# A change to a kernel

A Trainium2 kernel in Tile. Each change is traced through the code before it is run; then its result is given, and at the end why.

## The inputs

From the reference program:

~~~python
D_MODEL = 1024
BATCH = 1
SEQ = 512
DEPTH = 1
CHUNK = 64
Q_BLOCK = 128
DA_HEADS = 4
DA_HEAD_DIM = 64
DA_WIDTH = DA_HEADS * 2 * DA_HEAD_DIM
SB_HEADS = 8
SB_HEAD_DIM = 64
SB_WIDTH = SB_HEADS * SB_HEAD_DIM
MIX_WIDTH = DA_WIDTH + SB_WIDTH
IN_WIDTH = 3 * DA_WIDTH + 3 * SB_WIDTH
REL_BUCKETS = 32
REL_MAX_DIST = 128
N_GROUPS = 4
EXPERTS_PER_GROUP = 8
N_EXPERTS = N_GROUPS * EXPERTS_PER_GROUP
TOP_K = 2
EXPERT_HIDDEN = 512
MOE_BLOCK = 256
EPS = 1e-6
CTX_LEN = 256
GRID_W = 64
FOURIER_GROUPS = 4
FOURIER_GROUP_DIM = 128
FOURIER_WIDTH = FOURIER_GROUPS * FOURIER_GROUP_DIM
MLA_HEADS = 8
QK_NOPE_DIM = 64
QK_ROPE_DIM = 32
V_HEAD_DIM = 64
Q_LORA_RANK = 256
KV_LORA_RANK = 128
MIX_WIDTH_2 = FOURIER_WIDTH + MLA_HEADS * V_HEAD_DIM
KV_COL = FOURIER_WIDTH + Q_LORA_RANK
IN_WIDTH_2 = FOURIER_WIDTH + Q_LORA_RANK + KV_LORA_RANK + QK_ROPE_DIM
D_FF = -(-8 * D_MODEL // (3 * 256)) * 256
ROPE_BASE = 10000.0
NORM_EPS = 1e-6
_drawn_inputs = setup_inputs
def setup_inputs(seed=0):
    out = dict(first_inputs(seed))
    for name, value in second_inputs(seed + 1).items():
        if name != "x":
            out[name + "_2"] = value
    return out
def setup_inputs(seed=0):
    import zlib
    import numpy as np
    out = dict(_drawn_inputs(seed))
    spreads = {}
    factors = {'qn_g': 2.677,
     'kn_g': 3.153,
     'lam_q1': 62.068,
     'sb_out_g': 2.824,
     'b_router_g': 53.608,
     'b_router_e': 6.544,
     'ctx_2': 3.155,
     'g_q_a_2': 8.0,
     'g_kv_a_2': 2.978,
     'lam_k2': 2.77,
     'subln_g': 4.071,
     'g_ffn': 2.86,
     'b_ada_2': 3.83,
     'g_post_mix_2': 4.877,
     'g_pre_ffn_2': 3.261,
     'g_post_ffn_2': 4.54}
    for name, (base, spread) in spreads.items():
        noise = np.random.default_rng([zlib.crc32(name.encode()), seed]).standard_normal(out[name].shape)
        drawn = base * np.exp(spread * noise) if base else spread * noise
        out[name] = __import__('jax').numpy.asarray(drawn.astype(out[name].dtype))
    for name, factor in factors.items():
        out[name] = (out[name] * factor).astype(out[name].dtype)
    return out
~~~

## The kernel

This version passes the check below. Parts that the changes do not touch are left out, as marked.

~~~python
import collections
import contextlib
import itertools
import math
import numpy as np
import concourse.bass as bass
from concourse import mybir
F32 = mybir.dt.float32
F32R = mybir.dt.float32r
BF16 = mybir.dt.bfloat16
I32 = mybir.dt.int32
AF = mybir.ActivationFunctionType
ALU = mybir.AluOpType
AX = mybir.AxisListType
PSUM = bass.MemoryType.PSUM
DRAM = bass.MemoryType.DRAM
P = 128
S = 512
D = 1024
NT = S // P
KD = D // P
EPS = 1e-6
NEG = -1e30
def constants():
# ... lines 25 to 45 left out
    c["rows"] = np.concatenate([
# ... lines 47 to 63 left out
def packed(I):
    c = constants()
    f = lambda a: np.asarray(a).reshape(-1)
    rows = np.zeros((P, P), np.float32)
    r = 0
    for nm, k in ROWS:
        rows[r:r + k] = f(I[nm]).reshape(k, -1) if f(I[nm]).size == k * P else np.tile(f(I[nm]), 2)
        r += k
    sq = c.pop("sq")
    c["sq"] = np.concatenate([sq[:, :P], rows, sq[:, P:]], axis=1)
    c["small"] = np.concatenate(
        [f(I["g_ffn"]).reshape(P, KD), f(I["c_2"]).reshape(P, KD), f(I["c_ctx_2"]).reshape(P, KD), c.pop("tok1"),
         np.concatenate([I["w_router_g"][0].reshape(P, KD, 4), I["w_router_e"][0].reshape(P, KD, 32)],
                        axis=2).reshape(P, -1), c.pop("rows")], axis=1)
# ... lines 78 to 84 left out
NW = 3
# ... lines 86 to 89 left out
PLACES = np.array([next(_small if n == 4 else _large) for n in STEPS for _ in range(n)])
class K:
    def __init__(self, tc, I, out, upto=9):
        self.tc, self.nc, self.I, self.out = tc, tc.nc, I, out
# ... lines 94 to 100 left out
        ):
            self.cp, self.kp, self.sm, self.dp = cp, kp, sm, dp
            pool = lambda nm, bufs=1: tc.tile_pool(name=nm, bufs=bufs, reuse_waits="tile")
            with tc.tile_pool(name="xgp", bufs=2) as self.xp, contextlib.ExitStack() as banks:
# ... lines 105 to 110 stand in the diff
                with pool("wst2", NW2) as self.wp2:
                    with pool("wsp2", 1) as self.sp, pool("p2") as p2:
                        self.phase2(p2)
                    if upto >= 3:
                        with pool("wsp3", 2) as self.sp, pool("p3a") as p:
# ... lines 116 to 121 stand in the diff
                for t in range(NT):
                    self.nc.sync.dma_start(out[t * P:(t + 1) * P, :], self.x[:, t, :])
    @contextlib.contextmanager
    def banks(self):
# ... lines 126 to 130 left out
        ):
            yield
    def name(self, s):
        self.n += 1
        return f"{s}_{self.n}"
# ... lines 136 to 145 left out
    def half(self, i):
        return tuple(self.kp.tile([P, 4, S], F32R, tag=f"{b}{i}", name=self.name(f"{b}{i}")) for b in ("hi", "lo"))
# ... lines 148 to 152 left out
    def xg(self, dt=F32):
        return self.xp.tile([P, 4, 512], dt, tag="xg", name=self.name("xg"))
    def slot(self, dt=F32):
        return self.wp2.tile([P, 2048], dt, tag="w", name=self.name("w"))
    def expert(self, ws, tiles=None):
        out = []
        for i in range(2):
            out.append([])
            for src in ws:
                k, n = src.shape[1], src.shape[2]
                w = tiles.pop(0) if tiles else self.slot()
                w = w.rearrange("p (k n) -> p k n", n=n)
# ... lines 165 to 174 stand in the diff
        return v
    def split(self, src, gain=None, dst=None, eng=None):
        nc = self.nc
        m, n = src.shape
        if dst is None:
            dst = [self.sp.tile([P, 512], F32R, tag=f"w{b}", name=self.name(f"w{b}"))[:m, :n] for b in ("hi", "lo")]
        if gain is not None:
            self.split_to(*dst, src, gain)
            return dst
        hi, lo = dst
        nc.scalar.activation(hi, src, AF.Copy)
        (eng or nc.vector).tensor_tensor(lo, src, hi.bitcast(F32), ALU.subtract)
        return hi, lo
# ... lines 188 to 211 left out
        for _ in range(3):
# ... lines 213 to 219 left out
    def setup(self, win):
        nc, I, cp = self.nc, self.I, self.cp
        cst = cp.tile([P, 2 * P], F32, name="cst")
# ... lines 223 to 229 stand in the diff
        xd(0)
        wd(0)
        wd(1)
# ... lines 233 to 247 left out
    def setup_rest(self):
        nc, I, cp = self.nc, self.I, self.cp
        csq = self.tmp[:, 3584:3840]
# ... lines 251 to 255 left out
        self.identb, self.sbmask, self.tri, self.ones = (cb[:, i * P:(i + 1) * P] for i in range(4))
# ... lines 257 to 263 left out
    def norm_rows(self, src, sq):
        nc = self.nc
        nt = src.shape[1]
        ss = self.sm.tile([P, 16], F32, tag="ss", name=self.name("ss"))
        for t in range(nt):
            nc.scalar.activation(sq[:, :D], src[:, t, :], AF.Square, accum_out=ss[:, t:t + 1])
        return self.rsqrt(ss[:, :nt], 1.0 / D, nt)
    def split_to(self, hi, lo, src, gain):
        nc = self.nc
        nc.scalar.activation(hi, src, AF.Identity, scale=gain)
        nc.vector.scalar_tensor_tensor(lo, src, gain, hi.bitcast(F32), ALU.mult, ALU.subtract)
    def phase1(self, p1):
        nc, I, tc = self.nc, self.I, self.tc
        v, sc, te, gp = nc.vector, nc.scalar, nc.tensor, nc.gpsimd
        T = lambda shape, nm, dt=F32, bufs=1: p1.tile(shape, dt, tag=nm, bufs=bufs, name=self.name(nm))
        win = I["w_in"][0].rearrange("(k p) n -> p k n", p=P)
        w = self.setup(win)
# ... lines 281 to 287 stand in the diff
                ps = self.psum()
                for j in range(4):
                    te.transpose(ps[:, j * P:(j + 1) * P], self.xin[:, t, (4 * i + j) * P:(4 * i + j + 1) * P], self.ident)
                hi, lo = (b[:, :, t * P:(t + 1) * P] for b in halves[i])
                pv = ps.rearrange("p (j q) -> p j q", j=4)
                sc.activation(hi, pv, AF.Copy)
                v.tensor_tensor(lo, pv, hi.bitcast(F32), ALU.subtract)
# ... lines 295 to 314 left out
        for i, f in enumerate((0.125, -0.125)):
# ... lines 316 to 320 left out
        tmp = self.tmp
        oh = tmp[:32, :768]
# ... lines 323 to 327 left out
        bt = tmp[:, 768:1408]
# ... lines 329 to 332 left out
        both = self.kp.tile([P, 2, 4, S], F32, tag="x", name="dak_bias")
# ... lines 334 to 340 left out
        lv = tmp[:, 3204:3460].rearrange("p (i d) -> p i d", i=4)
        nc.sync.dma_start(tmp[:, 3204:3460], I["lams"].to_broadcast([P, 256]))
        ld = T([P, 4], "ld")
        lp = tmp[:, 3460:3524]
        for i in range(2):
            v.tensor_tensor(lp, lv[:, 2 * i, :], lv[:, 2 * i + 1, :], ALU.mult)
            v.tensor_reduce(ld[:, i:i + 1], lp, AX.X, ALU.add)
        sc.activation(ld[:, 2:4], ld[:, 0:2], AF.Exp)
        lam = T([P, 1], "lam")
# ... lines 350 to 365 stand in the diff
                sc.activation(rrow, ps, AF.Copy)
            for k in range(KD):
                wh, wl = self.split(w[:, k, :], gain(k))
                for j in range(4):
                    s = slice(j * P, (j + 1) * P)
                    self.mm3(ac[j], (wh[:, s], wl[:, s]), hx(k), k == 0, k == KD - 1)
# ... lines 372 to 389 stand in the diff
            for k in range(KD):
                wb = self.split(w[:, k, :], gain(k))
                for t in range(NT):
                    s = slice(t * P, (t + 1) * P)
                    self.mm3(ac[t], hx(k, s), wb, k == 0, k == KD - 1)
                    if k == KD - 1:
                        done(t, ac[t])
                yield
        def values(dst):
            return lambda t, a: v.tensor_scalar(dst[t], a, rx[:, t:t + 1], None, ALU.mult)
        def normed(dst, g):
            def done(t, a):
                raw = dst[:, t, :]
# ... lines 403 to 408 left out
                gp.tensor_tensor(sq, raw.rearrange("p (h d) -> p h d", d=64),
# ... lines 410 to 416 left out
                later.append(turn)
# ... lines 418 to 420 left out
        ada = self.ada(T)
        def finish(o, t, nh, put, scale=None):
            dh = 512 // nh
            oc = T([P, 512], "oc")
            if scale is None:
                sc.activation(oc, o, AF.Copy)
            else:
                for h in range(nh):
                    hs = slice(h * dh, h * dh + dh)
                    sc.activation(oc[:, hs], o[:, hs], AF.Copy, scale=scale[:, h:h + 1])
            sq = T([P, 512], "nsq", bufs=2)
            gp.tensor_tensor(sq, oc, oc, ALU.mult)
# ... lines 433 to 435 left out
            gp.tensor_tensor(sq.rearrange("p (h d) -> p h d", h=nh), oc.rearrange("p (h d) -> p h d", h=nh),
# ... lines 437 to 443 left out
        def weighted(o, w, n, vt, cols, bank, vec=False):
# ... lines 445 to 450 left out
            else:
                sc.activation(wt[:, :n], ps[:, :n], AF.Copy)
# ... lines 453 to 455 left out
        gp.memset(ones, 1.0)
        def attention(front, back, end, done, ahead):
            turns = [(t, j) for t in reversed(range(NT)) for j in range(4)]
            todo = collections.defaultdict(list)
            o = None
            u = 0
            while u < len(turns) or any(k >= u for k in todo):
                if u < len(turns):
                    t, j = turns[u]
                    todo[u + ahead].append((t, j, front(t, j)))
                for act in todo[u]:
# ... lines 467 to 473 left out
                    if j == 3:
                        todo[u + DL].append(end(t, o))
                        todo[u + DL].append(lambda t=t: done(t))
                u += 1
                yield
        def sb_front(t, j):
            n = (t + 1) * P
# ... lines 481 to 491 stand in the diff
                w = wbuf[(8 * t + 2 * j + a) % 8]
                for b, i in ((g, 1), (w, 0)):
# ... lines 494 to 496 left out
                (gp if a else v).tensor_tensor(w[:, :n - 1], w[:, :n - 1], g[:, 1:n], ALU.mult)
                ws.append(w)
            return ws
        def sb_back(t, j, o, ws):
            for a in range(2):
                h = 2 * j + a
                hs = slice(h * 64, h * 64 + 64)
                weighted(o[:, hs], ws[a], (t + 1) * P, sbv, hs, self.accum, a == 0)
        osb = {}
        def pair():
            return [self.sp.tile([P, 512], F32R, tag=f"w{b}", name=self.name(f"o{b}")) for b in ("hi", "lo")]
# ... lines 508 to 513 left out
        def da_front(t, h):
            n = (t + 1) * P
            z = [self.psum() for _ in range(2)]
            for a, r in enumerate(halves):
                te.matmul(z[a][:, :n], daq[r, t, h * P:(h + 1) * P], dak[r, :t + 1, h * P:(h + 1) * P],
                          start=True, stop=True)
# ... lines 520 to 526 stand in the diff
            v.tensor_scalar(st[:, 2:4], st[:, 0:2], -1.0, None, ALU.mult)
            for a in range(2):
                sc.activation(pr[a][:, :n], pr[a][:, :n], AF.Exp, bias=st[:, 2 + a:3 + a],
# ... lines 530 to 535 left out
            v.scalar_tensor_tensor(pr[1][:, :n], pr[1][:, :n], st[:, 7:8], pr[0][:, :n], ALU.mult, ALU.subtract)
# ... lines 537 to 541 left out
            put = lambda s, p: sc.activation(daq[:, t, :].rearrange("p (h q) -> p h q", h=4), p, AF.Identity,
                                             scale=self.cv("subln_g"))
            return finish(o, t, 4, put, nr[t])
# ... lines 545 to 555 stand in the diff
                raw = T([P, S], f"dav{b % 4}")
                nc.sync.dma_start(raw, wo[:, 4 * i + k, cs])
                hi, lo = (w[:, cs] for w in wos[i][k])
                sc.activation(hi, raw, AF.Copy)
                v.tensor_tensor(lo, raw, hi.bitcast(F32), ALU.subtract)
                if b % 2:
                    yield
# ... lines 563 to 565 left out
        def project(t):
            od = pair()
            sc.activation(od[0], daq[:, t, :], AF.Copy)
            v.tensor_tensor(od[1], daq[:, t, :], od[0].bitcast(F32), ALU.subtract)
            for n in range(2):
                cs = slice(n * 512, n * 512 + 512)
                ac = self.accum()
                for k in range(8):
                    ob = osb[t] if k < 4 else od
                    self.mm3(ac, [b[:, k % 4 * P:(k % 4 + 1) * P] for b in ob], [b[:, cs] for b in wos[k < 4][k % 4]],
                             k == 0, k == 7)
                x = self.x[:, t, cs]
                v.tensor_tensor(x, ac, x, ALU.add)
# ... lines 579 to 585 stand in the diff
                    yield
                yield from project(t)
                self.rstd[t] = self.rsqrt1(1.0 / D, st[:, t, 0:1], st[:, t, 1:2])
                route(t, logits(t), self.rstd[t])
                yield
# ... lines 591 to 611 stand in the diff
        for t in range(NT):
# ... lines 613 to 620 stand in the diff
            pass
    def ada(self, T):
        nc, I = self.nc, self.I
        v, sc, te, gp = nc.vector, nc.scalar, nc.tensor, nc.gpsimd
        kp = self.kp
        cs = T([P, KD, 32], "cs")
        gp.memset(cs, 0.0)
# ... lines 628 to 631 left out
        wa = I["w_ada_2"][0].rearrange("(p k) n -> p k n", p=P)
        for c in range(12):
            self.ada_chunk(T, cs, wa, c)
            yield
    def ada_chunk(self, T, cs, wa, c):
# ... lines 637 to 643 stand in the diff
                k = 4 * i + j
                te.matmul(ps[32 * j:32 * j + 32, :], cs[:, k, :], w[:, k, :], start=i == 0, stop=i == 1)
        ev = self.hid()
        sc.activation(ev, ps, AF.Copy)
# ... lines 648 to 650 left out
    def ada_end(self, T):
        nc, kp = self.nc, self.kp
        v, te, gp = nc.vector, nc.tensor, nc.gpsimd
        ra = self.hid().rearrange("p (j c) -> p j c", j=4)[:64]
        for i, n in enumerate((48, 16)):
            gp.dma_start(ra[48 * i:48 * i + n], self.adr[:, i, :n * P].rearrange("j (b p) -> b j p", p=P))
# ... lines 657 to 663 left out
        for i, nm in enumerate(("g_post_mix_2", "g_post_ffn_2")):
# ... lines 665 to 671 left out
        gp.dma_start(self.gm.rearrange("i (k p) -> (i k) p", p=P), gr)
        self.gain = kp.tile([P, 3, KD], F32, name="gain")
        for i, (nm, m) in enumerate((("g_pre_mix_2", 8), ("g_pre_ffn_2", 32), ("g_pre_mix_2", 56))):
# ... lines 675 to 677 left out
    def modulated(self, src, which, dst, tmp):
        nc = self.nc
        v, sc, te, gp = nc.vector, nc.scalar, nc.tensor, nc.gpsimd
        nt = src.shape[1]
        n = nt * P
        for k in range(KD):
            ps = self.accum()
            for t in range(nt):
                te.transpose(ps[:, t * P:(t + 1) * P], src[:, t, k * P:(k + 1) * P], self.ident)
            h = tmp()
            hi, lo = dst(k)
            v.tensor_scalar(h[:, :n], ps[:, :n], self.gain[:, which, k:k + 1], self.shift[which][:, k:k + 1],
                            ALU.mult, ALU.add)
            sc.activation(hi, h[:, :n], AF.Copy)
            gp.tensor_tensor(lo, h[:, :n], hi.bitcast(F32), ALU.subtract)
            yield
    def latent(self, ps, rows, ss, gains, dst):
# ... lines 695 to 697 left out
        nc.vector.tensor_scalar(rows, ps, rs, None, ALU.mult)
        for i, (g, d) in enumerate(zip(gains, dst)):
            tp = self.accum()
            nc.tensor.transpose(tp[:, :P], rows[:, i * P:(i + 1) * P], self.ident)
# ... lines 702 to 707 left out
    def context(self, junk, xv, w, tmp):
        nc = self.nc
        v, sc, te, gp = nc.vector, nc.scalar, nc.tensor, nc.gpsimd
# ... lines 711 to 715 left out
        dst = lambda k: [b[:, k, :] for b in hl]
        yield
        yield from self.modulated(xv, 2, dst, tmp)
        ac = [self.accum() for _ in range(NC)]
        for k in range(KD):
            wb = self.split(w[:, k, :])
            for t in range(NC):
                s = slice(t * P, (t + 1) * P)
                self.mm3(ac[t][:, :160], [d[:, s] for d in dst(k)], wb, k == 0, k == KD - 1)
        yield
        for t in range(NC):
            s = slice(t * P, (t + 1) * P)
            r = tmp()
# ... lines 729 to 731 left out
            yield
    def router_operands(self):
        nc, I = self.nc, self.I
        v, gp = nc.vector, nc.gpsimd
        T = lambda shape, nm, dt=F32: self.cp.tile(shape, dt, name=self.name(nm))
# ... lines 737 to 744 left out
        rows = small[:, 28 + 36 * KD:]
        self.own, self.expert_of, self.slot_of = rows[:, :32], rows[:, 32:33], {4: rows[:, 33:37], 2: rows[:, 37:39]}
# ... lines 747 to 756 left out
    def routing(self):
        nc = self.nc
        v, sc, te, gp = nc.vector, nc.scalar, nc.tensor, nc.gpsimd
        T = lambda shape, nm, dt=F32, bufs=1: self.rp.tile(shape, dt, tag=nm, bufs=bufs, name=self.name(nm))
        tt, ts, stt = v.tensor_tensor, v.tensor_scalar, v.scalar_tensor_tensor
        E = 32
        iota, iota1, desc, g2, wr, br, tok1, _ = self.router
# ... lines 764 to 766 left out
        def logits(t):
            xk = self.x[:, t, :].rearrange("q (p k) -> q k p", k=KD)
            ps = self.psum()
            for i in range(2):
# ... lines 771 to 774 left out
                sc.activation(hT, pt, AF.Copy)
# ... lines 776 to 779 left out
        def route(t, ps, rstd):
            f = st[:, t, 4:]
            pos = iter(range(80))
            def new(n):
                i = next(pos)
                for _ in range(n - 1):
                    next(pos)
# ... lines 787 to 815 left out
            ngm, pg, e2, g1, g2_ = new(1), new(1), new(1), new(1), new(1)
            ex, o2 = new(4), new(8)
            ts(ngm, gm, -1.0, None, ALU.mult)
            sc.activation(ex, L[:, :4], AF.Exp, bias=ngm, accum_out=pg)
            sc.activation(e2, m1, AF.Exp, bias=m2, scale=-1.0)
            stt(g1, e2, 1.0, pg, ALU.add, ALU.mult)
# ... lines 822 to 827 left out
    def phase2(self, p2):
        nc, I, tc = self.nc, self.I, self.tc
        v, sc, te, gp = nc.vector, nc.scalar, nc.tensor, nc.gpsimd
        T = lambda shape, nm, dt=F32, bufs=1: p2.tile(shape, dt, tag=nm, bufs=bufs, name=self.name(nm))
        tt, ts, stt = v.tensor_tensor, v.tensor_scalar, v.scalar_tensor_tensor
        E, CAP = 32, 64
        iota, iota1, desc, g2, wr, br, tok1, _ = self.router
        rt, Ab = self.rt, self.Ab
        first = [0]
        for n in STEPS:
            first.append(first[-1] + n)
        def weights(i):
# ... lines 840 to 845 left out
            for nm in ("w1", "w3", "w2"):
                if i:
                    src = [I[nm][0, bass.ds(e, 1)].rearrange("o (p k) n -> p (o k) n", p=P) for e in es]
                else:
                    src = [I[nm][0, e].rearrange("(p k) n -> p k n", p=P) for e in es]
                if n == 2:
                    out.append(self.expert(src))
                    continue
                kq = src[0].shape[1] // 4
                parts = []
                for q in range(4):
                    parts.append([])
                    for j in range(2):
                        w = self.slot().rearrange("p (e k n) -> p e k n", e=2, k=kq)
                        for e in range(2):
                            nc.sync.dma_start(w[:, e], src[2 * j + e][:, q * kq:(q + 1) * kq, :])
                            parts[q].append(w[:, e])
                out.append(parts)
# ... lines 864 to 867 left out
        def spread(t, rstd):
            if hs[t // 2] is None:
                hs[t // 2] = self.half(1 - t // 2)
            hi, lo = hv(t, 0), hv(t, 1)
            xk = self.x[:, t, :].rearrange("q (p k) -> q k p", k=KD)
            r = lambda b: b.rearrange("q (k p) -> q k p", k=KD)
            sc.activation(r(hi), xk, AF.Copy, scale=rstd)
            if t == 2:
                for h in (slice(0, KD // 2), slice(KD // 2, KD)):
                    xs = T([P, S], "pm").rearrange("q (k p) -> q k p", p=P)
                    gp.tensor_scalar(xs, xk[:, h], rstd, None, ALU.mult)
                    gp.tensor_tensor(r(lo)[:, h], xs, r(hi)[:, h].bitcast(F32), ALU.subtract)
            else:
                stt(r(lo), xk, rstd, r(hi).bitcast(F32), ALU.mult, ALU.subtract)
        def onehot(G, steps, t, src):
            for j, i in enumerate(steps):
                n = STEPS[i]
                c = P // n
                tt(G[:, t, j * P:(j + 1) * P].rearrange("p (e s) -> p e s", e=n),
                   iota1[:, None, :c].to_broadcast([P, n, c]),
                   src[:, t, first[i]:first[i + 1], None].to_broadcast([P, n, c]), ALU.is_equal)
        def gather(xg, G, ks, m):
            for k in ks:
                ps = self.psum()
                for i, (b, t) in enumerate((b, t) for t in range(NT) for b in range(2)):
                    te.matmul(ps[:, :m], hv(t, b)[:, k * P:(k + 1) * P], G[:, t, :m],
                              start=i == 0, stop=i == 2 * NT - 1)
                scaled(xg[:, k, :m], ps[:, :m], k)
        def scaled(dst, ps, k):
            if k % 2:
                sc.activation(dst, ps, AF.Copy, scale=g2[:, k:k + 1])
            else:
                ts(dst, ps, g2[:, k:k + 1], None, ALU.mult)
        def slots(G, steps, src):
# ... lines 902 to 904 left out
            gates = src[:, :, E + p0:E + p0 + n]
            v.tensor_copy(rs[:, :, :n], gates)
            tt(rs[:, :, n:2 * n], gates, rs[:, :, :n].bitcast(F32), ALU.subtract)
# ... lines 908 to 912 left out
            sc.activation(row, ps[:2 * n + 1, :m], AF.Copy)
            yield
# ... lines 915 to 919 left out
            for j, i in enumerate(steps):
# ... lines 921 to 928 left out
            yield gc
# ... lines 930 to 933 left out
        gp.memset(bd, 0.0)
        def sort():
# ... lines 936 to 942 left out
            for i, a in enumerate((key[:, 0], ps[:64, :E])):
# ... lines 944 to 949 left out
            sc.activation(rT, pt[:64, :], AF.Copy)
            yield
            ps = self.psum()
            for i, a in enumerate((self.expert_of, col[:, 1:2])):
# ... lines 954 to 960 left out
            yield
# ... lines 962 to 966 left out
        next(order)
        for t in range(NT):
            spread(t, self.rstd[t])
        def table():
            left = T([P, E], "left")
            tt(left, cnt[:, 1], self.order[2], ALU.subtract)
# ... lines 973 to 988 left out
            tt(f[:, 0], iota[:, :NB], f[:, 0], ALU.subtract)
# ... lines 990 to 1000 left out
        new_xg = lambda: self.xg().rearrange("p a (b s) -> p (a b) s", b=2)
        xg = new_xg()
        acs = [self.accum() for _ in range(4)] + [self.psum() for _ in range(3)]
        acs.append(self.po.tile([P, 512], F32, tag="o", name=self.name("o")))
# ... lines 1005 to 1009 left out
        for k in range(KD):
            scaled(xg[:, k, :P], part(k), k)
        next(order)
        _, gc = slots(G, (0,), rt)
        combine, nx, got, over = [], None, [], []
        N = len(STEPS)
        for i in range(N):
# ... lines 1017 to 1019 left out
            if i == 0 or (j == 0 and ahead):
# ... lines 1021 to 1025 left out
                todo[1].append(lambda s=sl: next(s))
                got = []
                todo[3].append(lambda s=sl, g=got: g.append(next(s)))
            if ahead:
                m = P * len(ahead)
                if i == 0:
                    todo[0].append(lambda x=nx, g=G, m=m: gather(x, g, range(4), m))
                k0 = 4 * j
                todo[2].append(lambda x=nx, g=G, k=k0, m=m: gather(x, g, (k, k + 1), m))
                todo[3].append(lambda x=nx, g=G, k=k0, m=m: gather(x, g, (k + 2, k + 3), m))
            for p, f in zip((0, 1), combine):
                todo[p].append(f)
            if i == 1:
                todo[4].append(lambda: self.ada_end(T))
            if i == 2:
                todo[4].append(lambda: over.extend(table()))
            w1, w3, w2 = weights(i) if i else load
            last = i == N - 1
            if last:
                more = self.next_weights()
                todo[4].append(self.split_next)
            c = 0 if i == 0 else j
            combine = self.expert_step(T, xg, c * P, STEPS[i], P, w1, w3, w2, gc[:, 0, c:c + 1], gc[:, 1, c:c + 1],
# ... lines 1049 to 1052 left out
            if j and not last:
                xg = nx
                gc, = got
        tab, tabi = over
        _, (nb,) = nc.values_load_multi_w_load_instructions(tabi[:, NB:], min_val=0, max_val=NB)
        with tc.For_i(0, nb, 1) as ib:
# ... lines 1059 to 1073 left out
            ts(rv[:, :, 0], rv[:, :, 0], cur[:, 1:2], None, ALU.subtract)
# ... lines 1075 to 1083 left out
            xg = new_xg()
            for k in range(KD):
                ps = self.psum()
                for i, (b, t) in enumerate((b, t) for t in range(NT) for b in range(2)):
                    te.matmul(ps[:, :CAP], hv(t, b)[:, k * P:(k + 1) * P], G[:, t, :CAP],
                              start=i == 0, stop=i == 2 * NT - 1)
                ts(xg[:, k, :CAP], ps[:, :CAP], g2[:, k:k + 1], None, ALU.mult)
            w1, w3, w2 = (self.expert([I[nm][0, bass.ds(ei, 1)].rearrange("o (p k) n -> p (o k) n", p=P)],
                                      more[2 * i:2 * i + 2]) for i, nm in enumerate(("w1", "w3", "w2")))
            for f in self.expert_step(T, xg, 0, 1, CAP, w1, w3, w2, gc[:, 0, :1], gc[:, 1, :1], iota):
# ... lines 1094 to 1112 left out
    def expert_step(self, T, xg, c0, ne, m, w1, w3, w2, gate, tok, iota, todo=()):
        nc = self.nc
        v, sc, te, gp = nc.vector, nc.scalar, nc.tensor, nc.gpsimd
        rows = [slice(m // ne * e, m // ne * (e + 1)) for e in range(ne)]
# ... lines 1117 to 1120 left out
        for i, (w, a) in enumerate(zip((w1, w3), ac)):
            kp = KD // len(w)
            for k in range(KD):
                for e, r in enumerate(rows):
                    te.matmul(a[r, :], xg[:, k, c0 + r.start:c0 + r.stop], w[k // kp][e][:, k % kp, :],
# ... lines 1126 to 1137 left out
        sc.activation(hT[:, :, :m], ps[:, :4 * m].rearrange("p (k s) -> p k s", k=4), AF.Copy)
# ... lines 1139 to 1143 left out
        for k in range(4):
            for n in range(2):
                for e, r in enumerate(rows):
# ... lines 1147 to 1150 left out
        for n in range(2):
            ys.append(self.split(y[n][:m], None, [T([P, S], f"y{b}", F32R)[:m] if n else self.hid(F32R)[:m]
                                                  for b in ("hi", "lo")]))
# ... lines 1154 to 1162 left out
    def phase3(self, u, banks):
        tc = self.tc
        pool = lambda nm: tc.tile_pool(name=nm, bufs=1, reuse_waits="tile")
        with contextlib.ExitStack() as again:
            with pool("mix") as self.pm:
# ... lines 1168 to 1177 left out
                with pool("p3c") as p:
                    y = p.tile([P, NT, D], F32, name="y_mix")
                    ready = self.mix_out(p, y)
                    halves = [self.half(0), self.half(1)]
                    tmp = lambda: p.tile([P, S], F32, tag="h", bufs=2, name=self.name("h"))
                    tiles = [self.normed_tile(1, t, y[:, t, :], halves, tmp) for t in range(NT)]
                    first = self.gate_first(self.picker(halves), tiles, ready)
            with pool("p3d") as p:
                self.ffn(p, self.picker(halves), first)
# ... lines 1187 to 1190 left out
    def project2(self, p):
        nc, I = self.nc, self.I
        v, sc, te, gp = nc.vector, nc.scalar, nc.tensor, nc.gpsimd
        T = lambda shape, nm, dt=F32, bufs=1: p.tile(shape, dt, tag=nm, bufs=bufs, name=self.name(nm))
        tmp = lambda: T([P, S], "h", bufs=2)
        win = I["w_in_2"][0].rearrange("(k p) n -> p k n", p=P)
        rows, xn0, xn1, xc, wc, junk = self.free
        xn = [xn0, xn1]
        rows = rows[:, :NT * 416].rearrange("p (t n) -> p t n", t=NT)
# ... lines 1200 to 1205 left out
        gp.dma_start(self.rope, I["rope"].rearrange("p t (a f) -> p t a f", a=4))
        self.kr = small[:, 28:28 + 6 * 32].rearrange("p (t n) -> p t n", t=6)
        lat = [self.xg(F32R).rearrange("p a s -> p (a s)") for _ in range(2)]
        self.qa = [b[:, :2 * S].rearrange("p (k s) -> p k s", k=2) for b in lat]
        self.kv = [b[:, 2 * S:2 * S + 768] for b in lat]
        halves = [self.half(0), self.half(1)]
        hx = self.picker(halves)
        nt = [self.normed_tile(0, t, xn[t // 2][:, t % 2 * D:t % 2 * D + D], halves, tmp) for t in range(NT)]
        context = self.context(junk[:, :D], xc, wc, tmp)
        ac = [self.accum() for _ in range(NT)]
        later = []
        def finish(t):
            row = rows[:, t, :]
            sc.activation(row, ac[t][:, :416], AF.Copy)
            ss = self.sm.tile([P, 2], F32, tag="ssn", name=self.name("ssn"))
            cols = slice(0, 256), slice(256, 384)
            for i, c in enumerate(cols):
# ... lines 1223 to 1225 left out
            for i, c in enumerate(cols):
# ... lines 1227 to 1236 left out
            later.append(turn)
        for t in (0, 0, 1, 2, 3):
            next(nt[t])
        for t in range(NT):
            for k in range(KD):
                wb = self.wl(k)
                if k == 2 and t < NT - 1:
                    next(nt[t + 1])
# ... lines 1245 to 1247 left out
        for k in range(KD):
# ... lines 1249 to 1254 left out
            for _ in range(3):
                next(context, None)
        for _ in context:
            pass
        u = self.half(1)
        for j in range(4):
            sc.activation(u[0][:, j, :], ac[j], AF.Copy)
            v.tensor_tensor(u[1][:, j, :], ac[j], u[0][:, j, :].bitcast(F32), ALU.subtract)
        return u
    def fourier(self, p, u):
        nc, I = self.nc, self.I
        v, sc, te, gp = nc.vector, nc.scalar, nc.tensor, nc.gpsimd
        T = lambda shape, nm, dt=F32, bufs=1: p.tile(shape, dt, tag=nm, bufs=bufs, name=self.name(nm))
        tmp = self.pm.tile([P, 4096], F32, tag="mix0", name=self.name("dft"))
        db = self.wp.tile([P, 4096], F32R, tag="w", name=self.name("dh"))
        kt = self.big()
        dc = tmp[:, 2048:2304]
        nc.sync.dma_start(dc, I["dft_c"])
        wf = tmp[:, 2304:2816].rearrange("p (g d) -> p g d", g=4)
        nc.sync.dma_start(wf, I["w_fourier_2"][0].rearrange("g c d -> c g d"))
        dt = tmp[:, :2048].rearrange("p (t i n) -> p t i n", t=NT, i=2)
# ... lines 1276 to 1278 left out
        heads = self.heads(0, kt, self.accum, tmp[:, 3328:], tmp[:, 2816:3328])
        for _ in range(4):
            next(heads)
        ab = [T([P, 4, 2, P], f"ab{b}", F32R) for b in range(2)]
        for i in range(2):
# ... lines 1284 to 1286 left out
            sc.activation(ab[0][:, :, i, :], pv, AF.Copy)
            v.tensor_tensor(ab[1][:, :, i, :], pv, ab[0][:, :, i, :].bitcast(F32), ALU.subtract)
# ... lines 1289 to 1291 left out
        for t in range(NT):
            sc.activation(dh[0][:, t], dt[:, t], AF.Copy)
            v.tensor_tensor(dh[1][:, t], dt[:, t], dh[0][:, t].bitcast(F32), ALU.subtract)
        um = [b.rearrange("p j s -> p (j s)").rearrange("p (f t i d) -> p f t i d", f=2, t=NT, i=2)
              for b in self.pair("mix1")]
        def first(g):
            ua = [b[:, g % 2] for b in um]
            for t in range(NT):
# ... lines 1300 to 1304 left out
                sc.activation(ua[0][:, t], pv, AF.Copy)
                v.tensor_tensor(ua[1][:, t], pv, ua[0][:, t].bitcast(F32), ALU.subtract)
# ... lines 1307 to 1309 left out
        for g in range(4):
# ... lines 1311 to 1321 left out
            sc.activation(c1, cs[0][:, :258], AF.Copy)
            f = T([P, S], "f", bufs=1)
            v.tensor_tensor(f[:, :256], c1[:, :256], cs[1][:, :256], ALU.subtract)
            v.tensor_copy(f[:, 256:257], c1[:, 256:257])
            v.tensor_tensor(f[:, 257:][:, ::-1], c1[:, 1:256], cs[1][:, 1:256], ALU.add)
            hi, lo = (b[:, g, :] for b in self.mix[0])
            sc.activation(hi, f, AF.Copy)
            gp.tensor_tensor(lo, f, hi.bitcast(F32), ALU.subtract)
            for _ in range(3):
                next(heads, None)
        for _ in heads:
            pass
    def heads(self, g, kt, bank, wqv, wkv):
        nc, I = self.nc, self.I
        v, sc, te, gp = nc.vector, nc.scalar, nc.tensor, nc.gpsimd
        T = lambda shape, nm, dt=F32, bufs=1: self.ph.tile(shape, dt, tag=nm, bufs=bufs, name=self.name(nm))
# ... lines 1338 to 1345 left out
        def columns(r, dst, s):
# ... lines 1347 to 1350 left out
            sc.activation(dst[0][:96, :, s], pv, AF.Copy)
            v.tensor_tensor(dst[1][:96, :, s], pv, dst[0][:96, :, s].bitcast(F32), ALU.subtract)
# ... lines 1353 to 1355 left out
        for i in range(6 + NT):
            r = T([P, 4, 96], "rows", bufs=2)
            ps = bank()
            if i < 6:
                t, dst = i, kT
# ... lines 1361 to 1364 left out
                gp.tensor_copy(r[:, :, 64:], self.kr[:, t, None, :].to_broadcast([P, 4, 32]))
            else:
                t, dst = i - 6, qT
# ... lines 1368 to 1372 left out
            sc.activation(r[:, :, :64], pv[:, :, :64], AF.Copy)
            if last:
                columns(*last)
            last = r, dst, s
            yield
        columns(*last)
    def rotate(self, dst, src, t, T):
        v = self.nc.vector
        nh = src.shape[1]
# ... lines 1382 to 1385 left out
        for i in range(2):
            v.tensor_tensor(m[2 * i], h(src, i), cos, ALU.mult)
            v.tensor_tensor(m[2 * i + 1], h(src, 1 - i), sin, ALU.mult)
        v.tensor_tensor(h(dst, 0), m[0], m[1], ALU.subtract)
        v.tensor_tensor(h(dst, 1), m[2], m[3], ALU.add)
    def attend2(self, p):
        nc, tc = self.nc, self.tc
        v, sc, te, gp = nc.vector, nc.scalar, nc.tensor, nc.gpsimd
        T = lambda shape, nm, dt=F32, bufs=1: p.tile(shape, dt, tag=nm, bufs=bufs, name=self.name(nm))
# ... lines 1395 to 1400 left out
        ):
# ... lines 1402 to 1415 left out
            def columns(h, sums, e, st):
                v.tensor_copy(sums[:, h:h + 1], st[:, 2:3])
                xs = []
                for c in range(2):
# ... lines 1420 to 1423 left out
                    if c:
                        sc.activation(x, tr[:, :384], AF.Copy)
                    else:
                        v.tensor_copy(x, tr[:, :384])
                    xs.append(x)
                return xs
            def values(j, o, xs):
                for kt in range(6):
                    for a in range(2):
                        te.matmul(o[64 * a:64 * a + 64, j * P:(j + 1) * P], self.vts[kt][:, 2 * j + a, :],
                                  xs[a][kt // 3][:, kt % 3 * P:(kt % 3 + 1) * P], start=kt == 0, stop=kt == 5)
            def end(g, t, o, sums):
                v.reciprocal(sums, sums)
                rb = small().rearrange("p (h d) -> p h d", h=4)
                gp.tensor_copy(rb, sums[:, :, None].to_broadcast([P, 4, 64]))
                def turn():
# ... lines 1440 to 1443 left out
                    hi, lo = (b[:, 2 * g:2 * g + 2, t * P:(t + 1) * P] for b in self.mix[1])
                    r = small()
                    sc.activation(r, ps[:, :256], AF.Copy)
                    v.tensor_tensor(r, o[:, :256], r, ALU.mult)
                    pv = r.rearrange("p (j q) -> p j q", j=2)
                    sc.activation(hi, pv, AF.Copy)
                    gp.tensor_tensor(lo, pv, hi.bitcast(F32), ALU.subtract)
                return turn
            for g in range(2):
                if g:
                    kt, raw = self.big(), self.big()
# ... lines 1455 to 1458 left out
                todo = collections.defaultdict(list)
                xs = []
                for u in range(16 + 8):
                    if u < 16:
                        t, h = divmod(u, 4)
                        todo[u + 2].append((t, h, *front(t, h)))
# ... lines 1465 to 1471 left out
                            sums = self.sm.tile([P, 4], F32, tag="sums", name=self.name("sums"))
# ... lines 1473 to 1492 left out
    def normed_tile(self, which, t, y, dst, tmp):
        nc = self.nc
        v, sc, te, gp = nc.vector, nc.scalar, nc.tensor, nc.gpsimd
        ss = self.sm.tile([P, 2], F32, tag="ssn", name=self.name("ssn"))[:, :1]
        x = self.x[:, t, :]
        sc.activation(y, x, AF.Square, accum_out=ss)
# ... lines 1499 to 1501 left out
        for i in range(2):
# ... lines 1503 to 1514 left out
            hi, lo = (b[:, :, t * P:(t + 1) * P] for b in dst[i])
# ... lines 1516 to 1522 left out
        for _ in range(2):
# ... lines 1524 to 1529 left out
    def mix_out(self, p, y):
        nc, I = self.nc, self.I
        wo = I["w_out_2"][0].rearrange("(k p) n -> p k n", p=P)
        ho = self.picker(self.mix)
        T = lambda shape, nm, dt=F32, bufs=1: p.tile(shape, dt, tag=nm, bufs=bufs, name=self.name(nm))
# ... lines 1535 to 1571 left out
    def ffn(self, p, hx, first):
        nc, I = self.nc, self.I
        v, sc, te, gp = nc.vector, nc.scalar, nc.tensor, nc.gpsimd
        T = lambda shape, nm, dt=F32, bufs=1: p.tile(shape, dt, tag=nm, bufs=bufs, name=self.name(nm))
# ... lines 1576 to 1649 left out
~~~

## The check

Each version is built for the chip and then run in the instruction-level simulator with its race detector on. The run must end, and the outputs must be finite and agree with the reference within bounds. A version can fail by a data race, a semaphore race, a deadlock, NaN or inf, wrong values, a read of memory that it has not written, or a refusal by the build. The simulator fills memory that was never written with NaN and refuses most reads of bytes that still belong to an earlier tile. Tile gives a tile its slot at its first write; tiles of one tag take their slots in the order in which the code first writes them, while other ready work may be reordered; a deadlock over slots is found when the kernel is built.

## Change 1, to the kernel above

~~~diff
--- before.py
+++ after.py
@@ -105,6 +105,7 @@
                 banks.enter_context(self.banks())
                 route = pool("route")
                 self.rp = route.__enter__()
+                self.nbig = {"w": 2, "wa": 1}
                 with (pool("wsp", 3) as self.sp, tc.tile_pool(name="wst", bufs=NW) as self.wp,
                       tc.tile_pool(name="p1", bufs=1) as p1):
                     self.phase1(p1)
@@ -116,6 +117,7 @@
                             u = self.project2(p)
                 route.__exit__(None, None, None)
                 if upto >= 3:
+                    self.nbig = {"w": NW}
                     with pool("wsp4", 3) as self.sp, pool("wst3", NW) as self.wp:
                         self.phase3(u, banks)
             if upto < 3:
@@ -165,10 +167,10 @@
                 self.nc.sync.dma_start(w, src[:, i * k // 2:(i + 1) * k // 2, :])
                 out[i].append(w)
         return out
-    def big(self):
-        return self.wp.tile([P, 4096], F32, tag="w", name=self.name("w"))
-    def chunk(self, src):
-        w = self.big()
+    def big(self, tag="w", dt=F32):
+        return self.wp.tile([P, 4096], dt, tag=tag, bufs=self.nbig[tag], name=self.name(tag))
+    def chunk(self, src, tag="w"):
+        w = self.big(tag)
         k, n = src.shape[1], src.shape[2]
         v = w[:, :k * n].rearrange("p (k n) -> p k n", k=k)
         self.nc.sync.dma_start(v, src)
@@ -223,7 +225,7 @@
         nc.sync.dma_start(cst, I["sq"][:, :2 * P])
         self.ident = cst[:, :P]
         self.xin = self.big().rearrange("p (t d) -> p t d", t=NT)
-        self.tmp = self.big()
+        self.tmp = self.big("wa")
         w = self.big().rearrange("p (k n) -> p k n", k=KD)
         xd = lambda t: nc.sync.dma_start(self.xin[:, t, :], I["x"][0, t * P:(t + 1) * P, :])
         wd = lambda i: nc.sync.dma_start(w[:, 2 * i:2 * i + 2, :], win[:, 2 * i:2 * i + 2, 1024:1536])
@@ -281,7 +283,7 @@
         halves = [self.half(0), self.half(1)]
         hx = self.picker(halves)
         parts = [[self.xg(F32R) for _ in range(2)], [T([P, 4, S], "daq", F32R),
-                                                         T([P, 4, 2, S], "sbq", F32R)[:, :2].rearrange("p j a s -> p (j a) s")]]
+                                                         T([P, 2, 4, S], "sbq", F32R)[:, 0]]]
         gain = lambda k: self.cv("g_attn", k)
         def columns(t):
             for i in range(2):
@@ -350,16 +352,16 @@
         v.tensor_tensor(lam, ld[:, 2:3], ld[:, 3:4], ALU.subtract)
         v.tensor_scalar(lam, lam, 0.8 - 0.6, None, ALU.add)
         halves = [slice(64 * a, 64 * a + 64) for a in range(2)]
-        sbq = T([P, 4, 2, S], "sbq", F32R)
-        klo = self.xg(F32R)
+        sbq = T([P, 2, 4, S], "sbq", F32R)
+        sbk = [T([P, 4, S], "sbk", F32R), self.xg(F32R)]
         sbv = self.xg()
         sbv = [sbv[:, t, :] for t in range(NT)]
         daq = T([P, 4, S], "daq")
-        def proj_cols(c, dst, lo, twice):
+        def proj_cols(c, dst, scaled):
             w = self.chunk(win[:, :, c * 512:(c + 1) * 512])
             ac = [self.accum() for _ in range(4)]
-            if twice:
-                rrow = T([P, S], "g", bufs=3)
+            if scaled:
+                rrow = T([P, S], "p", bufs=4)
                 ps = self.psum()
                 for t in range(NT):
                     te.matmul(ps[:, t * P:(t + 1) * P], rx[:, t:t + 1].to_broadcast([P, P]), self.ident, start=True, stop=True)
@@ -372,18 +374,12 @@
                 yield
             for j in range(4):
                 t = ac[j]
-                if twice:
-                    t = T([P, S], "g", bufs=3)
+                if scaled:
+                    t = T([P, S], "p", bufs=4)
                     v.tensor_tensor(t, ac[j], rrow, ALU.mult)
-                d, l = dst(j), lo(j)
-                his = [b[r] for b, r in zip(d, halves)]
-                for r, hi in zip(halves, his):
-                    sc.activation(hi, t[r], AF.Copy)
-                for r, hi in zip(halves, his):
-                    v.tensor_tensor(l[r], t[r], hi.bitcast(F32), ALU.subtract)
-                for a in range(2):
-                    o = halves[1 - a]
-                    gp.dma_start(d[a][o], (d[a] if twice else l)[halves[a]])
+                hi, lo = (b[:, j, :] for b in dst)
+                sc.activation(hi, t, AF.Copy)
+                v.tensor_tensor(lo, t, hi.bitcast(F32), ALU.subtract)
         def proj_rows(c, done):
             w = self.chunk(win[:, :, c * 512:(c + 1) * 512])
             ac = [self.accum() for _ in range(4)]
@@ -481,11 +477,13 @@
             s = slice(t * P, n)
             z = [self.psum() for _ in range(2)]
             nk = max(n, 256)
-            for a, r in enumerate(halves):
-                te.matmul(z[a][:, :nk], sbq[:, j, a, s], sbk[j][a][:, :nk], start=True, stop=False)
-                te.matmul(z[a][:, :nk], sbq[r, j, a, s], klo[r, j, :nk], start=False, stop=False)
-            for a in range(2):
-                te.matmul(z[a][:, s], self.identb, self.sbmask, start=False, stop=True)
+            for i, (x, y) in enumerate(((0, 0), (1, 0), (0, 1))):
+                for a, r in enumerate(halves):
+                    te.matmul(z[a][:, :nk], sbq[r, x, j, s], sbk[y][r, j, :nk], start=i == 0, stop=False)
+            for i in range(2):
+                for a in range(2):
+                    r = halves[i ^ a]
+                    te.matmul(z[a][:, s], self.identb[r], self.sbmask[r], start=False, stop=i == 1)
             ws = []
             for a in range(2):
                 g = T([P, S], "g", bufs=3)
@@ -520,7 +518,7 @@
             pr = []
             st = self.sm.tile([P, 8], F32, tag="st", name=self.name("st"))
             for a in range(2):
-                p = T([P, S], f"sb{'qk'[a]}{h}")
+                p = T([P, S], "pg"[a], bufs=4 - a)
                 v.tensor_tensor_reduce(p[:, :n], z[a][:, :n], bias[h][:, 384 - t * P:], 1.0, -3e38,
                                        ALU.add, ALU.max, st[:, a:a + 1])
                 pr.append(p)
@@ -545,11 +543,11 @@
         wo = I["w_o"][0].rearrange("(k p) n -> p k n", p=P)
         wos = [None, None]
         def out_weights():
-            big = lambda: self.wp.tile([P, 4096], F32R, tag="w", name=self.name("wo")).rearrange("p (k n) -> p k n", k=4)
+            big = lambda tag: self.big(tag, F32R).rearrange("p (k n) -> p k n", k=4)
             rows = lambda b: [b[:, k] for k in range(4)]
-            wos[1] = list(zip(rows(big()), rows(big())))
+            wos[1] = list(zip(rows(big("w")), rows(big("w"))))
             lo = [b[:, 2 * k:2 * k + 2, :].rearrange("p a s -> p (a s)") for b in self.half(1) for k in range(2)]
-            wos[0] = list(zip(rows(big()), lo))
+            wos[0] = list(zip(rows(big("wa")), lo))
             blocks = [(i, k, n) for i in (1, 0) for k in range(4) for n in range(2)]
             for b, (i, k, n) in enumerate(blocks):
                 cs = slice(n * 512, n * 512 + 512)
@@ -579,7 +577,6 @@
                 sc.activation(T([P, S], "nsq", bufs=2), x, AF.Square, accum_out=st[:, t, n:n + 1])
                 yield
         def outputs():
-            yield from ada
             yield from out_weights()
             for t in reversed(range(NT)):
                 while t not in ready:
@@ -591,21 +588,18 @@
         self.rstd = [None] * NT
         ada = self.ada(T)
         da = attention(da_front, da_back, da_end, lambda t: None, 2)
-        sbk = []
-        def sbk_cols(j):
-            sbk.append([T([P, S], f"sb{'qk'[a]}{j}", F32R) for a in range(2)])
-            return sbk[j]
+        chunks = ((3, 7), (3, 7), (2, 6), (1, 4, 7), (1, 4, 7))
         for i, steps in enumerate((
                 proj_rows(0, normed(daq, "qn_g")), proj_rows(1, normed(dak, "kn_g")),
-                proj_cols(3, lambda j: [sbq[:, j, a, :] for a in range(2)],
-                          lambda j: T([P, S], "g", F32R, bufs=3) if j < 3 else T([P, S], "oc", F32R), False),
-                proj_rows(5, values(sbv)), proj_cols(4, sbk_cols, lambda j: klo[:, j, :], True))):
+                proj_cols(3, [sbq[:, i] for i in range(2)], False),
+                proj_rows(5, values(sbv)), proj_cols(4, sbk, True))):
             for k, _ in enumerate(steps):
                 if k > 2 and later:
                     later.popleft()()
                 if i > 1 and not later:
                     next(da, None)
-            next(ada)
+                if k in chunks[i]:
+                    next(ada)
         for _ in da:
             pass
         self.x = self.kp.tile([P, NT, D], F32, tag="x", name="x_sb")
@@ -613,8 +607,6 @@
             nc.sync.dma_start(self.x[:, t, :], I["x"][0, t * P:(t + 1) * P, :])
         wbuf = [b[:, i, :].bitcast(F32) for b in self.half(0) for i in range(4)]
         fill = outputs()
-        for _ in range(3):
-            next(fill)
         for _ in attention(sb_front, sb_back, sb_end, ready.add, 3):
             next(fill, None)
         for _ in fill:
@@ -637,7 +629,7 @@
         nc, I = self.nc, self.I
         v, sc, te, gp = nc.vector, nc.scalar, nc.tensor, nc.gpsimd
         ba = self.cols[:, self.col["b_ada_2"]:self.col["b_ada_2"] + 48]
-        w = self.chunk(wa[:, :, c * 512:(c + 1) * 512])
+        w = self.chunk(wa[:, :, c * 512:(c + 1) * 512], "wa")
         ps = self.accum()
         for i in range(2):
             for j in range(4):
~~~

### Trace

1. Hunks in order.
 - `self.nbig = {"w": 2, "wa": 1}` for phase 1, `{"w": NW}` before phase 3.
 - `big` and `chunk` take a tag, and pass `bufs=self.nbig[tag]`.
 - `self.tmp` moves to tag `wa`.
 - The `sbq` tile becomes `[P, 2, 4, S]`, with the hi/lo index first.
 - `sbk` becomes one `[P, 4, S]` tile plus one `xg` tile.
 - `proj_cols` writes plain hi/lo and drops the partition-moving DMAs; its temporaries use tag `p`, 4 slots.
 - `sb_front` uses 64-row matmuls and a mask split in two row halves.
 - `da_front` takes tags `p` and `g`.
 - `out_weights` uses `w`, `w`, `wa`.
 - `outputs` no longer drains `ada`; `ada` is stepped inside the projections by `chunks`.
 - The three early `next(fill)` calls go.
 - `ada_chunk` loads into `wa`.

2. Weight slots. Each slot is 4096 * 4 = 16 KiB. Before there were 3 under `w`; now there are 2 under `w` and 1 under `wa`, the same bytes. First trips: `xin` and `w` take the two `w` slots, `tmp` takes `wa`. `proj_rows(0)` loads its chunk after the readers of the first `w` and `proj_rows(1)` after the `xin` readers. The first `ada` chunk comes at step k=3 of `proj_rows(0)`, after the printed `tmp` reads (`lp`, `lv`, `bt`). At the end, `big("w")` twice and `big("wa")` follow the last projection chunks and the twelfth ada chunk. In phase 3 the only tag is `w` with 3, and the printed `tag="w"` tile in `fourier` uses the pool's default there, also `NW`. Closed for printed lines.

3. Does `ada` reach its end? The counts are 2+2+2+3+3 = 12, matching `for c in range(12)`. Both projection generators yield once per k, so 7 is reached. Nothing printed follows the twelfth yield, so the suspended generator loses nothing.

4. Space in `p1`. Gone: `sbq0..3` and `sbk0..3`, 8 * 2 KiB = 16 KiB. Added: `sbk` 8 KiB and `p` 4 * 2 KiB = 8 KiB. `sbq` is still 2*4*512*4 = 16 KiB. No growth is visible.

5. Banks: `ada_chunk` still says `ps = self.accum()`. The phase 2 line `acs = [self.accum() for _ in range(4)] + [self.psum() for _ in range(3)]` plus one `o` tile names eight banks, so `accum` has 4. At k=3 of `proj_rows(0)` all four are held by `ac[0..3]`, with matmuls for k=4..7 still to come. Can this lock? The ada matmul must wait for a release of `ac[0]`. The matmuls for k=4..7 need `ac` and the split tiles, neither of which ada feeds, so they are ready work that may pass the blocked one. `done` then reads `ac[t]` and ada proceeds. The next `wa` load waits for those matmuls. In `proj_cols` the release comes after step k=7, with the same reasoning. The overlap is lost, but no cycle shows. The definition of `hid` is left out, so a small risk stays.

6. Tags `p` and `g`. In `proj_cols(4)`, `rrow` holds one `p` slot to the end. DA fronts at u have backs at u+2, so at most three turns are live when a front is written: 3 for `g`; `pr[0]`, in `p`, is last read in its own front, so `p` needs 1 + 1 = 2 of its 4. At the tail all fronts and backs have been written, so `p` holds only `rrow` and the `t` tiles. This fits if the back reads its probabilities when called; part of `weighted` and the bank DA passes are left out.

7. `proj_cols` operands. Unscaled: `hi` comes from PSUM by ScalarE, `lo` by VectorE with one PSUM input. Scaled: `t` is in SBUF at partition 0, like `hi`. All 128 rows are filled for each j, so head 2j+a sits in rows 64a..64a+63 of both `sbq` and `sbk`. The swapped copies served the old 128-row product and have no reader left. `xg` order: `sbv` is written in `proj_rows(5)`, `sbk[1]` later, as `klo` was.

8. Arithmetic of `sb_front`. The pairs (0,0), (1,0), (0,1) are hi*hi, lo*hi, hi*lo. `start` is set only at i=0, once per bank. For t=0, nk = 256 and those key columns exist; for t=3, nk = 512. The mask: `identb[0:64].T @ sbmask[0:64]` gives the upper output rows and zero below, and the other half gives the rest. Each z gets both halves, so the values are right.

9. Row tiles of `sb_front`. The score matmuls keep z[0] on rows 0..63 and z[1] on rows 64..127. The mask loop with `r = halves[i ^ a]` issues: M1 z[0] from rows 0..63; M2 z[1] from rows 64..127; M3 z[0] from rows 64..127; M4 z[1] from rows 0..63. So z[0] is written by row tile 0 (scores and M1) and then by row tile 64 (M3), in the same bank and on all four quadrants. z[1] has the mirrored pair M2 and M4. What orders M1 before M3? Both are on TensorE, so Tile gives only queue order. The Trainium skill's PSUM page states that different row tiles may not access one bank at the same time, that software must synchronise them, and that two such writes raise a collision. The old code ended each z with a full 128-row mask matmul, which shares rows with whatever preceded it. The new halves are disjoint in rows.

10. Does the interleave save it? M3 shares its rows with M2, and M2 is issued after M1 with equal width 128, so M1 should have streamed out by M3's start. The Trainium skill's TensorE page also says that matmuls start and complete in program order. That makes an actual overlap short or absent, but it is no wait: rows 0..63 and 64..127 are independent tiles and M3's writes can follow M1's drain by only a few nanoseconds. No semaphore or shared row separates the two writes to z[0]. The `i ^ a` order lessens the hazard without closing it. It recurs in all 16 front turns.

11. Removed early `next(fill)`. `out_weights` has 16 blocks, so 8 yields, all before `project(3)`; the closing `for _ in fill` drains the rest after `ready` is full. `raw` in `dav*` follows the end of DA. Closed.

12. Weighing. The values look right, the slots fit, and the `accum` demand inside the projections is likely absorbed by reordering. The one rule left unmet is the pair of row tiles writing one PSUM bank in the mask step. The forecast is a PSUM bank conflict between unordered TensorE writes. A pass is quite possible if the detector credits in-order completion; a slot deadlock through `accum` ranks after that.

Verdict before the run: it fails with a data race (chance of passing: 42 in 100).

### Result

The version failed with a data race.

~~~text
PsumBankConflict: PSUM bank conflict (core 0): PE WRITE(ps_409_1993) and the earlier PE WRITE(ps_409_1993) both use PSUM bank 6, partitions 0-31, and nothing orders them: the earlier instruction is PE instruction #871 and engine PE is only synchronized with PE instructions through #851. PSUM collision: two Tensor Engine matmuls from different row tiles (stationary operands at SBUF partitions 0 and 64, tiling mode 64x128) write the same PSUM bank quadrant (partitions 0-127 and 0-127) without ordering. The PE array runs different row tiles of one tiling mode concurrently; on trn2 this is NRT error 1004 (PSUM_COLLISION) at 4 or more fp32 columns per matmul and silently wrong sums at 1-2 columns.
Prior Instruction I-2001 :  PE Matmult out=[dt.float32@ps_409_1993_set+384:[[512, 128], [1, 128]]] in=[dt.bfloat16@cb_333_set+128:[[512, 64], [1, 128]], dt.bfloat16@cb_333_set:[[512, 64], [1, 128]]] start_tensor_calc=False stop_tensor_calc=False tile_size=(64, 128) tile_position=(0, 0) ldweights=False 
Current Instruction I-2003 :  PE Matmult out=[dt.float32@ps_409_1993_set+384:[[512, 128], [1, 128]]] in=[dt.bfloat16@cb_333_set+32896:[[512, 64], [1, 128]], dt.bfloat16@cb_333_set+32768:[[512, 64], [1, 128]]] start_tensor_calc=False stop_tensor_calc=True tile_size=(64, 128) tile_position=(64, 0) ldweights=False  update:S[PE_49]+=9
~~~

## Trying a fix

Step 9 found it: in `ps_409_1993`, I-2001 (stationary partition 0) and I-2003 (partition 64) are two mask halves for one z, unordered in bank 6. Each z needs all 128 mask rows, so one full-row matmul per z must replace its two disjoint row tiles.

~~~diff
--- before.py
+++ after.py
@@ -481,8 +481,6 @@
                 for a, r in enumerate(halves):
                     te.matmul(z[a][:, :nk], sbq[r, x, j, s], sbk[y][r, j, :nk], start=i == 0, stop=False)
-            for i in range(2):
-                for a in range(2):
-                    r = halves[i ^ a]
-                    te.matmul(z[a][:, s], self.identb[r], self.sbmask[r], start=False, stop=i == 1)
+            for a in range(2):
+                te.matmul(z[a][:, s], self.identb, self.sbmask, start=False, stop=True)
             ws = []
             for a in range(2):
~~~

The score matmuls keep z[0] on rows 0..63 and z[1] on rows 64..127; the full mask matmul shares rows with both, as in the passing version. Its product equals the sum of the two halves, with no slot or byte added. `da_front` already keeps one row half per bank in its printed matmul. The remaining risk is a second fault after the stopped instruction, in the output weights, the tags `p` and `g`, or the left-out lines; a pass is more likely than not. Chance of passing: 82 in 100.

The patched version passed the check.

The run confirms that one full-row mask matmul per z removes the conflict and that no later fault appears in the simulator; the patched version was not run on a chip. It is a cure, and gives up only the row split of the mask; the 64-row score matmuls stay. "must replace" is too strong: a wait between the two halves written into one z would also order them. The printed code shows no other place to mend.

## Why change 1 failed

Different row tiles of one tiling mode may not write one PSUM bank quadrant at the same time, and software must order them; the rule is in the message and on the Trainium skill's PSUM page. Before the change the mask product used all 128 rows and the `klo` product kept each z on one row half, so no two different 64-row tiles wrote one z. The PSUM page reports the collision as measured for two such writes, so a chip can be exposed too; whether this interleaved order would collide on a chip was not run.

The trace in hindsight. The forecast was right, and step 9, which holds, decided it. Step 10 doubted whether in-order completion and the matmul between the two halves save them; the result settles that the checker gives no credit for either. The TensorE page's in-order completion and the PSUM page's measured row-tile collision stand side by side, and the checker follows the second. Step 5 named a possible slot deadlock through `accum`; the patched version keeps that code, builds and passes, so the doubt falls. Steps 5 and 6 rested partly on left-out lines (`hid`, `weighted`).

To carry over. When a full-row matmul is split into 64-row halves, list for each PSUM bank and 32-partition quadrant the row tile of every write. Two different row tiles of one tiling mode that write one bank quadrant with only queue order between them are reported as a conflict, even with another 64-row matmul into a different bank issued in between.
